# A change to a kernel

A Trainium2 kernel in Tile. Each change is traced through the code before it is run; then its result is given, and at the end why.

## The inputs

From the reference program:

~~~python
D_MODEL = 1024
BATCH = 1
SEQ = 512
DEPTH = 1
SSM_GROUP = 16
SSM_WIDTH = D_MODEL // 2
SSM_GROUPS = SSM_WIDTH // SSM_GROUP
SSM_STATE = 64
CONV_WIDTH = D_MODEL
CONV_K = 3
D_FF = 4 * D_MODEL
NORM_EPS = 1e-6
DT_MIN = 1e-3
DT_MAX = 1e-1
SPLIT_SIZES = (SSM_WIDTH, CONV_WIDTH, CONV_WIDTH, CONV_WIDTH, D_MODEL, D_MODEL)
IN_COLS = sum(SPLIT_SIZES)
SPLIT_POINTS = tuple(int(v) for v in np.cumsum(SPLIT_SIZES)[:-1])
CTX_LEN = 256
GRID_W = 64
MIX_W = D_MODEL
F_W = MIX_W // 2
F_GROUPS = 4
F_GROUP_W = F_W // F_GROUPS
DN_W = MIX_W - F_W
DN_HEADS = 4
DK = DN_W // DN_HEADS
DV = DN_W // DN_HEADS
QK_W = DN_HEADS * DK
V_W = DN_HEADS * DV
CONV_CH = 2 * QK_W + V_W
W_IN = F_W + CONV_CH + V_W + 4 * DN_HEADS
CHUNK = 64
N_GROUPS = 4
EXPERTS_PER_GROUP = 8
N_EXPERTS = N_GROUPS * EXPERTS_PER_GROUP
TOP_K = 2
D_EXPERT = D_MODEL // 2
MOE_BLOCK = 128
EPS = 1e-6
_drawn_inputs = setup_inputs
def setup_inputs(seed=0):
    out = dict(first_inputs(seed))
    for name, value in second_inputs(seed + 1).items():
        if name != "x":
            out[name + "_2"] = value
    return out
def setup_inputs(seed=0):
    import zlib
    import numpy as np
    out = dict(_drawn_inputs(seed))
    spreads = {}
    factors = {'lam_re': 64.0,
     'lam_im': 30.208,
     'log_dt': 28.752,
     'ssm_b_re': 39.779,
     'ssm_b_im': 31.544,
     'ssm_c_re': 38.712,
     'ssm_c_im': 40.552,
     'conv_b': 4.546,
     'norm_mlp_g': 2.725,
     'ctx_2': 5.347,
     'c_ctx_2': 8.0,
     'b_mod_2': 4.131,
     'norm1_g_2': 7.313,
     'onorm_g_2': 8.0,
     'norm2_g_2': 4.418,
     'b_group_2': 8.0,
     'b_router_2': 25.938,
     'final_g_2': 8.456}
    for name, (base, spread) in spreads.items():
        noise = np.random.default_rng([zlib.crc32(name.encode()), seed]).standard_normal(out[name].shape)
        drawn = base * np.exp(spread * noise) if base else spread * noise
        out[name] = __import__('jax').numpy.asarray(drawn.astype(out[name].dtype))
    for name, factor in factors.items():
        out[name] = (out[name] * factor).astype(out[name].dtype)
    return out
~~~

## The kernel

This version passes the check below. Parts that the changes do not touch are left out, as marked.

~~~python
import math
import numpy as np
from contextlib import ExitStack
from functools import partial
import concourse.bass as bass
from concourse import mybir
F32 = mybir.dt.float32
F32R = mybir.dt.float32r
BF16 = mybir.dt.bfloat16
I32 = mybir.dt.int32
AF = mybir.ActivationFunctionType
ALU = mybir.AluOpType
PSUM = bass.MemoryType.PSUM
P = 128
D = 1024
T = 512
# ... lines 17 to 22 left out
INLINE = 2
# ... lines 24 to 27 left out
def consts_np():
    f32 = np.float32
    p = np.arange(P)
    q = p % 64
    j64 = np.arange(64)
    j32 = np.arange(32)
    parts = {}
    parts["ident"] = np.eye(P)
    same = (p[:, None] // 64) == (p[None, :] // 64)
    parts["triF"] = same & (p[:, None] <= p[None, :])
    parts["triB"] = same & (p[:, None] >= p[None, :])
    parts["same"] = same
    parts["triS"] = p[:, None] < p[None, :]
    parts["mS0"] = j64[None, :] < q[:, None]
    parts["mS1"] = j64[None, :] > q[:, None]
    parts["mI0"] = j64[None, :] >= q[:, None]
    parts["mI1"] = j64[None, :] <= q[:, None]
    odd = (p // 32) % 2
    parts["qm"] = np.stack([odd - 1.0, -1.0 * odd, 1.0 - odd, odd], 1)
    parts["pm"] = np.stack([(p // 16) % 2 == 0, (p // 16) % 2 == 1], 1)
# ... lines 48 to 54 stand in the diff
        cols += v.shape[1]
    out["c_pack"] = np.concatenate([v.astype(f32) for v in parts.values()], 1)
    def cs(num, den):
        a = 2 * np.pi * ((num % den).astype(np.float64)) / den
        return np.cos(a).astype(f32), np.sin(a).astype(f32)
    c, s = cs(p[:, None] * p[None, :], P)
    out["c_dft1"] = np.concatenate([c, s], 1)
    t = np.arange(256)
    d2 = np.zeros((P, 2, 2, 2, 256), f32)
# ... lines 64 to 71 left out
class Kern:
    def __init__(self, tc, es, ins):
# ... lines 74 to 76 left out
        self.chunk = 0
# ... lines 78 to 81 left out
    def pool(self, name, bufs=1, space=None, es=None, **kw):
        es = es or self.es
        if space is None:
            return es.enter_context(self.tc.tile_pool(name=name, bufs=bufs, **kw))
        return es.enter_context(self.tc.tile_pool(name=name, bufs=bufs, space=space, **kw))
# ... lines 87 to 97 left out
    def weights(self, w, r0, kt, c0, cols):
# ... lines 99 to 102 left out
        for c in range(0, cols, P):
            H = self.wp.tile([P, 8, P], F32R, tag="wh", bufs=2, name=self.nm("wh"))
            L = self.wp.tile([P, 8, P], F32R, tag="wl", bufs=2, name=self.nm("wl"))
            nc.scalar.copy(H[:, :kt], W[:, :kt, c:c + P])
            self.lsub.tensor_sub(L[:, :kt], W[:, :kt, c:c + P], f(H[:, :kt]))
            yield H, L
    def accH(self, ps, H, aH, aL, k, sl=slice(None)):
        self.nc.tensor.matmul(ps, H[:, k], aH[:, k, sl], start=(k == 0), stop=False)
        self.nc.tensor.matmul(ps, H[:, k], aL[:, k, sl], start=False, stop=False)
    def acc3(self, ps, H, L, aH, aL, kt, sl=slice(None), begun=False):
# ... lines 113 to 117 left out
    def dense(self, w, aH, aL, consume, c0, ncols, r0=0, kt=8, fill=0, begun=()):
        m = 0
        for c in range(c0, c0 + ncols, 256):
            for H, L, *b in begun[m:] or self.weights(w, r0, kt, c, 256):
                ps = b[0] if b else self.pp.tile([P, T], F32, tag="acc", bufs=3, name=self.nm("acc"))
# ... lines 123 to 126 left out
    def split(self, src, H, L):
        self.nc.scalar.copy(H, src)
        self.nc.vector.tensor_sub(L, src, f(H))
    def rsqrt(self, out, v, w, q, scale, eps):
        V = self.nc.vector
        V.tensor_scalar(w, v, scale * 64 / 9, eps * 64 / 9, op0=ALU.mult, op1=ALU.add)
        V.tensor_scalar(out.bitcast(I32), w.bitcast(I32), -0.5, 1597463007.0, op0=ALU.mult, op1=ALU.add)
# ... lines 134 to 136 left out
        V.scalar_tensor_tensor(out, q, 5.0, out, op0=ALU.add, op1=ALU.mult)
        V.tensor_mul(q, out, out)
        V.scalar_tensor_tensor(q, q, -4.5 / 64, w, op0=ALU.mult, op1=ALU.mult)
        V.scalar_tensor_tensor(out, q, 1.5, out, op0=ALU.add, op1=ALU.mult)
# ... lines 141 to 144 left out
    def spread(self, ps, r, nt):
        nc = self.nc
        pt = self.pp.tile([P, T], F32, tag="tp", bufs=1, name=self.nm("tp"))
        nc.tensor.transpose(pt[:nt, :P], r, self.ident)
        rt = self.cp.tile([4, P], F32, tag="rt", bufs=2, name=self.nm("rt"))
        nc.vector.tensor_copy(rt[:nt], pt[:nt, :P])
        for t in range(nt):
            nc.tensor.matmul(ps[:, t * P:(t + 1) * P], self.ident[:nt, t:t + 1].broadcast_to([nt, P]), rt[:nt],
# ... lines 153 to 155 left out
    def exp_small(self, pool, out, x, shape, tag):
# ... lines 157 to 160 left out
        ki = pool.tile(shape, I32, tag=tag + "i", name=self.nm("ei"))
# ... lines 162 to 179 left out
    def setup(self):
# ... lines 181 to 189 left out
        ni = COFF["ident"][1]
        assert COFF["ident"][0] == 0
        nc.gpsimd.dma_start(pk[:, :ni], ins["c_pack"][:, :ni])
        self.c = {k: pk[:, o:o + n] for k, (o, n) in COFF.items()}
        self.ident = self.c["ident"]
# ... lines 195 to 197 left out
    def vectors(self):
# ... lines 199 to 218 left out
        ni = COFF["ident"][1]
# ... lines 220 to 226 left out
        pt = self.pp.tile([P, T], F32, tag="tp", bufs=1, name=self.nm("tp"))
        nc.tensor.transpose(pt[:, :32], lr, self.ident[:32, :32])
        nc.vector.tensor_copy(self.lam, pt[:, :32])
        tes.close()
    def transpose(self, out, in_, eng=None):
        nc = self.nc
        pt = self.pp.tile([P, T], F32, tag="tp", bufs=1, name=self.nm("tp"))
        nc.tensor.transpose(pt[:, :P], in_, self.ident)
        (eng or nc.vector).tensor_copy(out, pt[:, :P])
# ... lines 236 to 240 left out
    def to_cols(self, xt, take):
        for k in range(KD):
            pt = self.pp.tile([P, T], F32, tag="acc", bufs=3, name=self.nm("acc"))
            for t in range(4):
                self.nc.tensor.transpose(pt[:, t * P:(t + 1) * P], xt[:, t, k * P:(k + 1) * P], self.ident)
# ... lines 246 to 264 left out
    def s5_prep(self, kp, sp):
# ... lines 266 to 272 left out
        for g2 in range(2):
            src = ins["log_dt"][0].rearrange("(j g) -> g j", g=2)[g2:g2 + 1, :]
            nc.sync.dma_start(ldt[64 * g2:64 * g2 + 64, :], src.to_broadcast([64, 16]))
        V = nc.vector
# ... lines 277 to 281 left out
        V.tensor_scalar(k, k, MAGIC, None, op0=ALU.subtract)
# ... lines 283 to 289 left out
        V.tensor_scalar(q, r, 0.25, None, op0=ALU.mult)
# ... lines 291 to 295 left out
        V.scalar_tensor_tensor(s4, s4, 1.0, q, op0=ALU.add, op1=ALU.mult)
# ... lines 297 to 301 left out
        V.tensor_scalar(c4, c4, 1.0, None, op0=ALU.add)
# ... lines 303 to 331 left out
        abB = ab.unsqueeze(1).broadcast_to(FS)
        V.tensor_tensor(fa, abB, f(ph).unsqueeze(2).broadcast_to(FS), op=ALU.mult)
        V.tensor_scalar(fb, fa, MAGIC, MAGIC, op0=ALU.add, op1=ALU.subtract)
        V.tensor_sub(fa, fa, fb)
        V.tensor_tensor(fb, abB, pl.unsqueeze(2).broadcast_to(FS), op=ALU.mult)
# ... lines 337 to 348 left out
        qrB, qiB = (a.unsqueeze(2).broadcast_to(BS) for a in (qr, qi))
# ... lines 350 to 373 left out
    def s5(self, sp, u, zH, zL):
        nc = self.nc
        V, G = nc.vector, nc.gpsimd
        S = [P, T]
        def t(tag, bufs=1):
            return sp.tile(S, F32, tag=tag, bufs=bufs, name=self.nm(tag))
        st = {}
        for j in range(16):
            fr = t("fr")
            n = t("m1")
            V.tensor_tensor(fr.rearrange("p (a b) -> p a b", b=16),
                            self.fa[:, j, :32].unsqueeze(2).broadcast_to([P, 32, 16]),
# ... lines 386 to 435 left out
    def block1(self):
        nc, ins = self.nc, self.ins
        V, A = nc.vector, nc.scalar
        B = [P, KD, T]
# ... lines 440 to 465 left out
        cH = ap_.tile(B, F32R, tag="D", name="cH")
        cL = ap_.tile(B, F32R, tag="E", name="cL")
        cw, cb = self.v["conv_w"], self.v["conv_b"]
# ... lines 469 to 507 left out
        lp = tp = self.pool("late", es=aes)
# ... lines 509 to 511 left out
            s = tp.tile([P, T], F32, tag="sg", bufs=2, name=self.nm("sg"))
# ... lines 513 to 520 left out
        mH = ap_.tile(B, F32R, tag="D", name="mH")
        mL = ap_.tile(B, F32R, tag="E", name="mL")
        def take_gs(m, ps):
            s = tp.tile([P, T], F32, tag="sg", bufs=2, name=self.nm("sg"))
# ... lines 525 to 528 left out
        self.dense(w_in, xH, xL, take_gs, 3584, D, fill=1)
# ... lines 530 to 533 left out
        self.hT = hT = hp.tile(B, F32, tag="hT", name="hT")
# ... lines 535 to 548 left out
                s = tp.tile([P, T], F32, tag="sg", bufs=2, name=self.nm("sg"))
# ... lines 550 to 564 left out
            fH = ap_.tile(B, F32R, tag="D", name=self.nm("fH"))
            fL = ap_.tile(B, F32R, tag="E", name=self.nm("fL"))
            def take_f(m, ps):
                r = tp.tile([P, T], F32, tag="sg", bufs=2, name=self.nm("sg"))
# ... lines 569 to 573 left out
                ps = self.pp.tile([P, T], F32, tag="acc", bufs=3, name=self.nm("acc"))
                nc.tensor.matmul(ps, self.ones, sq, start=True, stop=True)
                w = tp.tile([P, T], F32, tag="sg", bufs=2, name=self.nm("sg"))
# ... lines 577 to 579 left out
                s = tp.tile([P, T], F32, tag="sg", bufs=2, name=self.nm("sg"))
# ... lines 581 to 587 left out
                            s = tp.tile([P, T], F32, tag="sg", bufs=2, name=self.nm("sg"))
# ... lines 589 to 670 left out
    def gates(self, dp, aH, aL, nt, ps=None):
        nc = self.nc
        V, A = nc.vector, nc.scalar
# ... lines 674 to 676 left out
            ps = self.pp.tile([P, T], F32, tag="acc", bufs=3, name=self.nm("acc"))
# ... lines 678 to 680 left out
        pt = self.pp.tile([P, T], F32, tag="tp", bufs=1, name=self.nm("tp"))
# ... lines 682 to 684 left out
        def t_(n):
            return dp.tile(S, F32, tag=n, name=self.nm(n))
# ... lines 687 to 692 left out
        A.activation(e, e, AF.Ln, bias=1.0)
        V.scalar_tensor_tensor(g, gx, 0.0, e, op0=ALU.max, op1=ALU.add)
        V.tensor_tensor(g, g, self.ea.unsqueeze(1).broadcast_to(S), op=ALU.mult)
        V.tensor_scalar(g, g, -1.0, None, op0=ALU.mult)
        return beta, g
    def delta(self, dp, nt, kT, k_tok, v_tok, beta, g, qT, Sb, fresh, E, oT):
        nc = self.nc
        V, A, M = nc.vector, nc.scalar, nc.tensor
# ... lines 701 to 705 left out
        def t_(tag, shape, dt=F32, bufs=1):
            return dp.tile(shape, dt, tag=tag, bufs=bufs, name=self.nm(tag))
# ... lines 708 to 711 left out
        ps = q_("gc")
# ... lines 713 to 721 left out
        V.tensor_tensor(egl, gl_ps, gc, op=ALU.subtract)
# ... lines 723 to 726 left out
        pt = self.pp.tile([P, T], F32, tag="tp", bufs=1, name=self.nm("tp"))
# ... lines 728 to 752 left out
        A.activation(Zf, Zf, AF.Exp, scale=-1.0)
# ... lines 754 to 819 left out
        D = {0: x1[:, :HT], 1: x2[:, HT:NI]}
# ... lines 821 to 828 left out
        for step in range(2):
            res = [q_("cp") for _ in range(nb2)]
            for i in range(NI):
                d, a = divmod(i, HT)
                for par in range(2):
                    src = slice(64 * par + 32 * (1 - d), 64 * par + 32 * (1 - d) + 32)
# ... lines 835 to 857 left out
        for d in range(2):
            u4 = U[:, d].rearrange("p (h t) j -> p h t j", t=nt)
            def sc(a):
# ... lines 861 to 963 left out
        ps = self.pp.tile([P, T], F32, tag="tp", bufs=1, name=self.nm("tp"))
# ... lines 965 to 967 left out
        pt = self.pp.tile([P, T], F32, tag="q", bufs=4, name=self.nm("pt"))
# ... lines 969 to 972 left out
        pt = self.pp.tile([P, T], F32, tag="tp", bufs=1, name=self.nm("tp"))
# ... lines 974 to 978 left out
        pt = self.pp.tile([P, T], F32, tag="tp", bufs=1, name=self.nm("tp"))
# ... lines 980 to 984 left out
        V, A = nc.vector, nc.scalar
# ... lines 986 to 1026 left out
            ps = self.pp.tile([P, T], F32, tag="acc", bufs=3, name=self.nm("acc"))
# ... lines 1028 to 1052 left out
    def x_path(self):
        nc, ins = self.nc, self.ins
        V, A, M, Q = nc.vector, nc.scalar, nc.tensor, nc.gpsimd
        B = [P, KD, T]
        nt = 4
        hT, hp = self.hT, self.hp
# ... lines 1059 to 1068 left out
            return self.pp.tile([P, T], F32, tag="acc", bufs=3, name=self.nm("acc"))
# ... lines 1070 to 1073 left out
        ps = acc_()
# ... lines 1075 to 1083 left out
        r1, e_ = (self.cp.tile([P, 4], F32, name=n) for n in ("r1", "s1"))
# ... lines 1085 to 1087 left out
        first = [(*hl, acc_()) for hl in self.weights(w, 0, 8, 1024, 256)]
# ... lines 1089 to 1108 left out
        def conv(tile_i, ps, out):
# ... lines 1110 to 1118 left out
            for n in range(nt_):
                A.activation(dg[:, n], self.ident, AF.Copy, scale=cols[n])
# ... lines 1121 to 1123 left out
        def behind(i, end):
            last = []
            def take(m, ps):
                y = y_()
                conv(i + m, ps, y)
                if last:
                    end(*last.pop())
                last.append((m, y))
                if m == 3:
                    end(*last.pop())
            return take
        def end_k(m, y):
            A.activation(y, y, AF.Silu)
            self.unit(y, kT[:, m], k_tok, nt, m)
        sq_ = dp.tile([P, 16], F32, name="ssq")
        def end_q(m, y):
            A.activation(qT[:, m], y, AF.Silu)
# ... lines 1141 to 1144 left out
        def end_v(m, y):
            A.activation(y, y, AF.Silu)
            self.tok(y, v_tok, nt, m)
        beta, g = self.gates(dp, xH, xL, nt, gps)
        self.rsqrt(r1, e_, *self.small4()[1:], 1.0 / D, 1e-6)
        pb = self.pp.tile([P, T], F32, tag="q", bufs=4, name=self.nm("bc"))
        self.spread(pb, r1, nt)
        for k in range(KD):
            V.scalar_tensor_tensor(hT[:, k], hT[:, k], gF[:, k:k + 1], pb, op0=ALU.mult, op1=ALU.mult)
        nc.scalar.dma_start(x2d, hT)
        E = hp.tile([P, 8, T], F32, tag="hT", name="E")
        late, Sb = {}, [self.S0]
        def oT_():
            late["o"] = dp.tile([P, 4, T], F32, tag="qT", name="oT")
            Sb.append(dp.tile([P, 8, P], F32, tag="pad0", name="S1"))
# ... lines 1160 to 1166 left out
        def take_z(m, ps):
            A.activation(zd[:, m], ps, AF.Silu)
        takes = {"k": (1024, behind(4, end_k)), "q": (512, behind(0, end_q)), "z": (2048, take_z),
                 "v": (1536, behind(8, end_v))}
        for part in ORDER.split():
            if len(part) == 3:
                c0, take = takes[part[0]]
                m0 = int(part[1])
                self.dense(w, xH, xL, lambda m, ps: take(m0 + m, ps), c0 + P * m0, P * int(part[2]),
                           begun=first if part[:2] == "k0" else ())
# ... lines 1177 to 1188 left out
        self.dense(w, xH, xL, lambda m, ps: A.copy(fT[:, m], ps), 0, 512)
# ... lines 1190 to 1196 left out
        for m in range(4):
# ... lines 1198 to 1202 left out
            for b in range(2):
# ... lines 1204 to 1211 left out
                A.copy(FH[:, 2 * b:2 * b + 2], pv)
# ... lines 1213 to 1238 left out
        on = self.v["onorm_g_2"]
        r, w_, q_ = self.small4(16)
        for t in range(nt):
            sq = y_()
            A.activation(sq, o_tok[:, t], AF.Square)
            V.tensor_reduce(w_[:, 4 * t:4 * t + 4], sq.rearrange("p (h e) -> p h e", h=4), axis=mybir.AxisListType.X,
# ... lines 1245 to 1248 left out
        for t in range(nt):
            o4 = o_tok[:, t].rearrange("p (h e) -> p h e", h=4)
            V.tensor_tensor(o4, o4, r[:, 4 * t:4 * t + 4].unsqueeze(2).broadcast_to([P, 4, P]), op=ALU.mult)
        for h in range(4):
            pt = self.pp.tile([P, T], F32, tag="q", bufs=4, name=self.nm("ot"))
            for t in range(nt):
                M.transpose(pt[:, t * P:(t + 1) * P], o_tok[:, t, h * P:(h + 1) * P], self.ident)
# ... lines 1256 to 1266 left out
        self.acc = rp.tile([P, 4, D], F32, name="x3")
# ... lines 1268 to 1272 left out
        gd = self.dr.tile([2, D], F32, name="gd")
# ... lines 1274 to 1279 left out
        ps = self.pp.tile([P, T], F32, tag="tp", bufs=1, name=self.nm("tp"))
        for k in range(KD):
            M.matmul(ps[:, :36], mx[:, 24 + k:25 + k].broadcast_to([P, P]), self.wr[:, k], start=(k == 0), stop=(k == KD - 1))
        V.tensor_add(self.br, self.br, ps[:, :36])
        V.tensor_tensor(self.wr, self.wr, G2.unsqueeze(2).broadcast_to([P, 8, 36]), op=ALU.mult)
        lt_ps = self.pp.tile([P, T], F32, tag="q", bufs=4, name="lt")
        def take_2(m, ps):
# ... lines 1287 to 1296 left out
            if m % 4 == 3:
                for t in range(4):
                    ps = self.pp.tile([P, T], F32, tag="q", bufs=4, name=self.nm("x3"))
                    for k in range(4):
                        M.transpose(ps[:, k * P:(k + 1) * P], hs[m - 3 + k][:, t * P:(t + 1) * P], self.ident)
                    A.copy(self.acc[:, t, P * (m - 3):P * (m + 1)], ps)
        self.dense(ins["w_out_2"][0], mO, mOl, take_2, 0, D, r0=512, kt=4)
        ps = acc_()
# ... lines 1305 to 1310 left out
    def route(self, lt_ps, r2):
        nc, ins = self.nc, self.ins
        V, A, M = nc.vector, nc.scalar, nc.tensor
        rp = self.rp
        self.xmd = self.dr.tile([T + 1, D], F32, name="xmd")
        es = ExitStack()
        self.ew.append(self.pool("ewb", reuse_waits="tile"))
        self.lp = lp = self.pool("lists")
        self.rank = lp.tile([P, 4, 32], F32, name="rank")
        self.vals = vals = lp.tile([P, 4, 16, 6], F32R, name="vals")
        self.toks = lp.tile([P, 4, 2], F32R, name="toks")
        self.extra = lp.tile([1, 33], I32, name="extra")
        self.both = lp.tile([1, 16], I32, name="both")
# ... lines 1324 to 1328 left out
        for h in range(2):
            A.copy(lt[:, 256 * h:256 * h + 256], lt_ps[64 * h:64 * h + 36, :256])
        lg_ps = self.pp.tile([P, T], F32, tag="tp", bufs=1, name="lg")
        for t in range(4):
            M.transpose(lg_ps[:, 36 * t:36 * t + 36], lt[:, t * P:(t + 1) * P], self.ident[:36, :36])
        for t in range(4):
            A.activation(self.rows[t].rearrange("q (h k p) -> q h k p", h=2, k=4),
                         self.acc[:, t].rearrange("q (h p k) -> q h k p", h=2, k=4), AF.Copy, scale=r2[:, t:t + 1])
# ... lines 1337 to 1341 left out
        def t_(*shape, dt=F32):
            cnt[0] += 1
            return xp.tile([P, *shape], dt, name=f"rt{cnt[0]}")
        L = t_(4, 36)
        V.tensor_tensor(L, lg_ps[:, :144].rearrange("p (t c) -> p t c", c=36),
                        r2.unsqueeze(2).broadcast_to([P, 4, 36]), op=ALU.mult)
        V.tensor_tensor(L, L, self.br.unsqueeze(1).broadcast_to([P, 4, 36]), op=ALU.add)
        X = mybir.AxisListType.X
        iota = self.c["iota"]
        def bc(a, n):
            return a.unsqueeze(2).broadcast_to([P, 4, n])
        def first_max(a, n):
            m, q, pm, oh = t_(4), t_(4, n), t_(4), t_(4, n)
            V.tensor_reduce(m, a, axis=X, op=ALU.max)
            V.tensor_tensor(q, a, bc(m, n), op=ALU.is_equal)
            V.scalar_tensor_tensor(q, q, -100.0, iota[:, :n].unsqueeze(1).broadcast_to([P, 4, n]),
                                   op0=ALU.mult, op1=ALU.add)
            V.tensor_reduce(pm, q, axis=X, op=ALU.min)
            V.tensor_tensor(oh, q, bc(pm, n), op=ALU.is_equal)
            return m, oh
        def softmax(a, m, n):
# ... lines 1363 to 1365 left out
            V.tensor_reduce(s, e, axis=X, op=ALU.add)
# ... lines 1367 to 1369 left out
        def pick(e, oh, n):
            q, s = t_(4, n), t_(4)
            V.tensor_mul(q, e, oh)
            V.tensor_reduce(s, q, axis=X, op=ALU.add)
# ... lines 1374 to 1378 left out
        ogB = og.unsqueeze(3).broadcast_to(S4)
        V.tensor_tensor(el, L[:, :, 4:].rearrange("p t (g e) -> p t g e", g=4), ogB, op=ALU.mult)
        V.tensor_reduce(elg, el.rearrange("p t g e -> p t e g"), axis=X, op=ALU.add)
# ... lines 1382 to 1386 left out
        def spread(a, b):
            V.tensor_tensor(a.rearrange("p t (g e) -> p t g e", g=4), ogB, b.unsqueeze(2).broadcast_to(S4), op=ALU.mult)
        V.tensor_add(oh12, o1, o2)
        spread(mk, oh12)
        V.tensor_copy(self.toks, self.c["tok"].unsqueeze(2).broadcast_to([P, 4, 2]))
        V.tensor_copy(vals[:, :, :, 0], self.c["tok"].unsqueeze(2).broadcast_to([P, 4, 16]))
# ... lines 1393 to 1403 left out
        V.tensor_scalar(ov, ov, MAGIC, MAGIC, op0=ALU.add, op1=ALU.subtract)
        V.tensor_scalar(ov, ov, 0.0, None, op0=ALU.max)
        V.tensor_copy(self.extra[:, :32], ov)
        V.tensor_reduce(q, ov, axis=X, op=ALU.max)
# ... lines 1408 to 1420 left out
        V.tensor_tensor(w12, o1, bc(p1, 8), op=ALU.mult)
        V.tensor_tensor(e2, o2, bc(p2, 8), op=ALU.mult)
# ... lines 1423 to 1425 left out
        v4 = vals.rearrange("p t (b a) v -> p t a b v", a=2)
# ... lines 1427 to 1429 left out
        V.tensor_scalar(tk, self.c["tok"], -float(T), None, op0=ALU.add)
        V.tensor_tensor(d2, s4[:, :, :, 0], s4[:, :, :, 1], op=ALU.add)
        for a in range(2):
            V.scalar_tensor_tensor(v4[:, :, a, :, 1], d2[:, :, a], float(T), bc(tk, 8), op0=ALU.mult, op1=ALU.add)
# ... lines 1434 to 1439 left out
    def moe(self, out):
        nc, ins, tc = self.nc, self.ins, self.tc
        V, A, M = nc.vector, nc.scalar, nc.tensor
        X = mybir.AxisListType.X
        mp = self.pool("moe", reuse_waits="tile")
        pp = self.pool("mps", space=PSUM)
        acc = self.acc
        wg, wu, wd = (ins[f"w_{n}_2"][0] for n in ("gate", "up", "down"))
        iota = self.c["iota"]
        r1 = self.rp.tile([P, 4, 512], F32, tag="h3a", name="moe1")
# ... lines 1450 to 1456 stand in the diff
            return pp.tile([P, 512], F32, tag=tag, bufs=bufs, name=self.nm(tag))
        def expert(i):
            return i % 4 * 8 + i // 4
        def chunk(name, dt=F32):
            c = self.chunk % NW
            self.chunk += 1
            return self.ew[c >= NA].tile([P, 2048], dt, tag=f"ew{c}", name=self.nm(name))
        def load(i):
            e = expert(i)
            ts = []
            for w, k0, n in ((wu, 0, 4), (wg, 0, 4), (wu, 4, 4), (wg, 4, 4), (wd, 0, 2), (wd, 2, 2)):
                tl = chunk("ew")
                if UNGATED < self.chunk <= NW:
                    A.copy(tl[0:1, 0:1], go)
                nc.sync.dma_start(tl.rearrange("p (k c) -> p k c", k=n),
                                  w[e, k0 * P:(k0 + n) * P].rearrange("(k p) c -> p k c" if n == 2 else "(p k) c -> p k c", p=P))
                ts.append(tl.rearrange("p (k c) -> p k c", k=n))
            return ts
        def onehot(p):
            oh = t_("oh", [P, 4, P], F32R, 2, self.lp)
            V.tensor_tensor(oh.rearrange("p t (e s) -> p t e s", e=2),
                            iota[:, :64].unsqueeze(1).unsqueeze(1).broadcast_to([P, 4, 2, 64]),
                            ranks(p).unsqueeze(3).broadcast_to([P, 4, 2, 64]),
                            op=ALU.is_equal)
            return oh
        def per_slot(oh, v):
            pw = p_("cb", 3)
            for t in range(4):
                M.matmul(pw[:, :v.shape[-1]], oh[:, t], v[:, t], start=(t == 0), stop=(t == 3))
            return pw
# ... lines 1487 to 1493 stand in the diff
            return idx
        def listed(pw, n, tag):
            w = t_("wv" + tag, [P, 2, 3], F32, 4)
            V.tensor_scalar(w[:, :, 0:3:2], pw[:, 0:2].unsqueeze(1).broadcast_to([P, 2, 2]), float(T), None, op0=ALU.add)
            V.tensor_reduce(w[:, :, 1], pw[:, 2:6].rearrange("p (e v) -> p e v", e=2), axis=X, op=ALU.add)
            for b in range(0, P, 2 * n):
                V.tensor_copy(w[b + n:b + 2 * n, 0], w[b:b + n, 0])
                V.tensor_copy(w[b:b + n, 1], w[b + n:b + 2 * n, 1])
# ... lines 1502 to 1518 stand in the diff
            return w, targets(w, 64, "")
        def columns():
            for hf in range(2):
                ps = p_("xt", 2)
                for k in range(4):
                    kk = 4 * hf + k
                    M.transpose(ps[:, k * P:(k + 1) * P], xt[:, kk * P:(kk + 1) * P], self.ident)
                for k in range(4):
# ... lines 1527 to 1533 stand in the diff
                if k >= start:
                    for fn in between[:3 if k < 6 else 1 if k == 6 else 0]:
                        fn()
                        between.remove(fn)
# ... lines 1538 to 1553 stand in the diff
            dn = p_("dn", 1)
            for q in range(4):
                for j in range(2):
                    M.matmul(dn[64 * j:64 * j + 64], hT[:, q], ws[4 + q // 2][:, q % 2, 512 * j:512 * j + 512],
                             start=(q == 0), stop=(q == 3), tile_position=(0, 64 * j), skip_group_check=True)
            self.turn = 4 - self.turn
            y = r1[:, self.turn]
            V.scalar_tensor_tensor(y, dn, wsl, m5, op0=ALU.mult, op1=ALU.mult)
            return y
        def down(ws, hT, wsl, idf, yy, tag=""):
            y = outputs(ws, hT, wsl)
            for j in range(2):
                cs = slice(512 * j, 512 * j + 512)
                a, b = slice(64 * j, 64 * j + 64), slice(64 - 64 * j, P - 64 * j)
                A.copy(yy[a, cs], y[a])
                V.tensor_sub(yy[b, cs], y[a], f(yy[a, cs]))
            oT = t_("oh" + tag, [P, T], F32R) if tag else t_("oh", [P, T], F32R, 2, self.lp)
            V.tensor_scalar(oT, iota, idf, None, op0=ALU.is_equal)
            return oT, yy
        def combined(es):
            def part(j, t):
                cs = slice(512 * j, 512 * j + 512)
                ps = p_("cb", 3)
                for n, (oT, yy) in enumerate(es):
                    M.matmul(ps, oT[:, t * P:(t + 1) * P], yy[:, cs], start=(n == 0), stop=(n == len(es) - 1))
                V.tensor_add(acc[:, t, cs], acc[:, t, cs], ps)
            return [partial(part, j, t) for j in range(2) for t in range(4) if es]
        def places(rank, o, n, tag):
            oh = t_("oh" + tag, [P, 4, P], F32R)
            ne = rank.shape[2]
            rk = t_("rk" + tag, [P, 4, ne])
            V.tensor_scalar(rk, rank, -float(o), None, op0=ALU.add)
            S_ = [P, 4, ne, n]
            for r in range(0, P, ne * n):
                V.tensor_tensor(oh[:, :, r:r + ne * n].rearrange("p t (e s) -> p t e s", e=ne),
                                iota[:, :n].unsqueeze(1).unsqueeze(1).broadcast_to(S_),
                                rk.unsqueeze(3).broadcast_to(S_), op=ALU.is_equal)
# ... lines 1591 to 1597 stand in the diff
                M.transpose(ps[:, 64 * k:64 * k + 64], xt1[r:r + 64, k * P:k * P + P], self.ident[r:r + 64, r:r + 64])
            return ps
        def normed(ps, xb):
            S_ = [P, 8, 64]
            V.tensor_tensor(xb, ps.rearrange("p (k s) -> p k s", k=8), self.gs[:, 0].unsqueeze(2).broadcast_to(S_), op=ALU.mult)
            V.tensor_tensor(xb, xb, self.gs[:, 1].unsqueeze(2).broadcast_to(S_), op=ALU.add)
            return xb
        def block_up(ws, xb, h):
            gu = p_("dn", 1)
            for k in range(8):
                for o in range(4):
                    j, c = divmod(o, 2)
                    M.matmul(gu[32 * o:32 * o + 32, :256], xb[:, k, 32 * h:32 * h + 32],
                             ws[2 * (k // 4) + j][:, k % 4, 256 * c:256 * c + 256],
                             start=(k == 0), stop=(k == 7), tile_position=(0, 32 * o), skip_group_check=True)
            sb, hb = (t_(n, [P, 256])[:64] for n in ("sb", "hb"))
            A.activation(sb, gu[64:, :256], AF.Silu)
            V.tensor_mul(hb, gu[:64, :256], sb)
            return hb
        def block_down(ws, w, hb, h, sx):
            pt = p_("tr", 1)
            for c in range(2):
                M.transpose(pt[:, c * 64:c * 64 + 64], hb[:, c * P:c * P + P], self.ident[:64, :64])
            hT = t_("hTb", [P, 4, 32])
            V.tensor_copy(hT.rearrange("p (c h) s -> p h c s", h=2), pt[:, :P].rearrange("p (h c s) -> p h c s", h=2, c=2))
            dn = p_("dn", 1)
            for q in range(4):
                for o in range(4):
                    M.matmul(dn[32 * o:32 * o + 32, :256], hT[:, q], ws[4 + q // 2][:, q % 2, 256 * o:256 * o + 256],
# ... lines 1627 to 1629 left out
            if sx is not None:
                scatter(sx, yb, 4)
                return
            yH = t_("hb", [P, 256], F32R)
            A.copy(yH, yb)
            for o in range(4):
                cs, a = slice(256 * o, 256 * o + 256), slice(32 * o, 32 * o + 32)
                A.copy(yyb[32 * h:32 * h + 32, cs], yb[a])
                V.tensor_sub(yyb[64 + 32 * h:96 + 32 * h, cs], yb[a], f(yH[a]))
        def more(p, pw):
            idx, w = index(pw, "1"), listed(pw, 32, "1")
            at = t_("at", [P, 1], bufs=3)
            V.tensor_scalar(at, pw[:, 0:1], float(T), None, op0=ALU.add)
            nx = nc.values_load(self.both[0:1, p:p + 1], min_val=0, max_val=28,
                                engines=[mybir.EngineType.Pool])
# ... lines 1645 to 1653 stand in the diff
            gather(xt1[64:], far[0][:, h:h + 1])
# ... lines 1655 to 1663 stand in the diff
            return nc.values_load(self.extra[0:1, e:e + 1], min_val=0, max_val=14, **kw)
        def longer(i, ws, nx, first, xb, far):
            w, sx = first[0], first[2]
            if sx is not None:
                sx = sx[:, i % 2:i % 2 + 1]
            with tc.If(nx > 0):
                with tc.If(nx > 1) as more_:
                    hb = block_up(ws, xb, i % 2)
                    wide_up(ws)
                    block_down(ws, w[:, i % 2], hb, i % 2, sx)
                    wide_down(ws, far[1][:, i % 2])
                    with ExitStack() as ies:
                        for b in range(1, INLINE):
                            ies.enter_context(tc.If(nx > 1 + 2 * b))
                            far = further(per_slot(places(ranks(i // 2), 96 + 64 * b, 64, "b"), vals(i // 2)))
                            rows2(far, i % 2)
                            wide_up(ws)
                            wide_down(ws, far[1][:, i % 2])
                with more_.Else():
                    block_down(ws, w[:, i % 2], block_up(ws, xb, i % 2), i % 2, sx)
# ... lines 1684 to 1686 left out
        with tc.high_priority():
            ohs = [onehot(p) for p in range(2)]
            pw = per_slot(ohs[0], self.toks)
            gather(xt, index(pw, ""))
            go = t_("go", [1, 1])
            A.copy(go, xt[0:1, 0:1])
        w0 = listed(per_slot(ohs[0], vals(0)), 64, "")
        wv = [(w0, targets(w0, 64, ""))]
        nc.scalar.dma_start(m5[:64], self.mod5[:, :512].to_broadcast([64, 512]))
        nc.scalar.dma_start(m5[64:], self.mod5[:, 512:].to_broadcast([64, 512]))
# ... lines 1697 to 1699 left out
        yyb, yx = t_("yyb", [P, D], F32R), t_("rows3", [P, D], F32R, pool=self.rp)
        for j in range(2):
            V.tensor_scalar(yyb[:, 512 * j:512 * j + 512], iota, 0.0, None, op0=ALU.mult)
            A.activation(xt1[:, 512 * j:512 * j + 512], iota, AF.Copy, scale=0.0)
        columns()
        oh1, oh2 = places(ranks(0), 64, 32, "b"), places(ranks(0), 96, 64, "2")
        firsts, far = [], None
        def ahead():
            nonlocal far
# ... lines 1709 to 1715 stand in the diff
            if h == 0 and p < 14:
                oh = onehot(p + 2)
# ... lines 1718 to 1750 stand in the diff
                else:
                    pw2 = per_slot(oh2, vals(p + 1))
            w, sx = wv[p]
            if p < 15:
# ... lines 1755 to 1761 stand in the diff
            elif i == 29:
# ... lines 1763 to 1796 stand in the diff
                cs = slice(512 * j, 512 * j + 512)
                parts[4 * j + t]()
                A.activation(sq[:, cs], acc[:, t, cs], AF.Square, accum_out=s2[:, t, j:j + 1])
            if t % 2:
                ss, r, w, q = (mp.tile([P, 2], F32, name=f"f{n}{t}") for n in "srwq")
                V.tensor_add(ss, s2[:, t - 1:t + 1, 0], s2[:, t - 1:t + 1, 1])
                self.rsqrt(r, ss, w, q, 1.0 / D, 1e-6)
                rr[t - 1], rr[t] = r[:, 0:1], r[:, 1:2]
        for t in range(4):
            a = acc[:, t]
            if t == 0:
                A.activation(a, a, AF.Copy, scale=rr[t])
                nc.gpsimd.tensor_tensor(a, a, fg, op=ALU.mult)
            else:
                V.scalar_tensor_tensor(a, a, rr[t], fg, op0=ALU.mult, op1=ALU.mult)
            (nc.sync, nc.scalar)[t % 2].dma_start(out[t * P:(t + 1) * P, :], a)
    def run(self, out):
        self.ppes = ExitStack()
# ... lines 1815 to 1821 stand in the diff
        self.ppes.close()
        self.moe(out)
_INS = ["x", "norm_mix_g", "w_in", "b_in", "lam_re", "lam_im", "log_dt", "ssm_b_re", "ssm_b_im", "ssm_c_re",
        "ssm_c_im", "ssm_d", "w_glu_a", "w_glu_b", "conv_w", "conv_b", "w_conv_out", "w_out", "norm_mlp_g", "w_ff1",
        "w_ff2", "norm_final_g", "c_2", "ctx_2", "c_ctx_2", "w_mod_2", "b_mod_2", "norm1_g_2", "w_in_2", "conv_w_2",
        "a_log_2", "dt_bias_2", "onorm_g_2", "w_out_2", "norm2_g_2", "w_group_2", "b_group_2", "w_router_2",
# ... lines 1828 to 1832 left out
def kernel(**inputs):
# ... lines 1834 to 1838 left out
    data = {n: np.ascontiguousarray(inputs[n]) for n in _INS}
    data.update(CONSTS)
    for name, a in data.items():
        arrays[f"in_{name}_dram"] = a
        ins[name] = nc.dram_tensor(f"in_{name}_dram", a.shape, mybir.dt.from_np(a.dtype), kind="ExternalInput").ap()
# ... lines 1844 to 1848 left out
~~~

## The check

Each version is built for the chip and then run in the instruction-level simulator with its race detector on. The run must end, and the outputs must be finite and agree with the reference within bounds. A version can fail by a data race, a semaphore race, a deadlock, NaN or inf, wrong values, a read of memory that it has not written, or a refusal by the build. The simulator fills memory that was never written with NaN and refuses most reads of bytes that still belong to an earlier tile. Tile gives a tile its slot at its first write; tiles of one tag take their slots in the order in which the code first writes them, while other ready work may be reordered; a deadlock over slots is found when the kernel is built. The race detector takes semaphore waits and drains, with what follows from them, as order. Queue order serves between TensorE's matmuls and transposes, except in the row-tile case below; on another engine it does not order a compute instruction's write after an earlier compute instruction's read, whatever the distance. It also counts as data races, when nothing orders them, two engines on one PSUM bank and 32-partition quadrant, reads included; two matmuls from different row tiles of one tiling mode into one bank and quadrant; and two Pool instructions in which different Q7 cores both read or both write the same 16 partitions, the cores being counted from each operand's start partition. A wait on an engine's compute instruction covers its earlier compute instructions. Most reads of SBUF or PSUM bytes last written under another tensor's name are refused, padding included.

## Change 1, to the kernel above

~~~diff
--- before.py
+++ after.py
@@ -48,7 +48,7 @@
     parts["ab"] = np.tile(np.concatenate([np.arange(32) * 16, np.arange(16)]), (P, 1))
     parts["iota"] = np.tile(np.arange(T), (P, 1))
     parts["tok"] = np.stack([p + P * t - T for t in range(4)], 1)
-    parts["sc"] = np.stack([4 * T + p // 64, 2 * (p % 64), 8 * T + p // 32, 4 * (p % 32)], 1)
+    parts["sc"] = np.stack([4 * T + p // 64, 8 * T + p // 32], 1)
     out, off, cols = {}, {}, 0
     for k, v in parts.items():
         off[k] = (cols, v.shape[1])
@@ -1450,7 +1450,7 @@
         yr = self.rp.tile([P, 2, D], F32R, tag="h3b", name="moey")
         xt, xs, xt1 = (self.rp.tile([P, D], F32, tag=f"rows{t}", name=f"moe2{t}") for t in range(3))
         xs = xs.rearrange("p (k s) -> p k s", k=8)
-        m5, sg, hid = r1[:, 0], r1[64:, 2], r1[:64, 2]
+        m5 = r1[:, 0]
         def t_(tag, shape, dt=F32, bufs=1, pool=mp):
             return pool.tile(shape, dt, tag=tag, bufs=bufs, name=self.nm(tag))
         def p_(tag, bufs):
@@ -1487,7 +1487,7 @@
         def gather(out_, idx):
             nc.gpsimd.indirect_dma_start(
                 out=out_, out_offset=None, in_=self.xmd,
-                in_offset=bass.IndirectOffsetOnAxis(ap=idx, axis=0))
+                in_offset=bass.IndirectOffsetOnAxis(ap=idx, axis=0), bounds_check=T - 1, oob_is_err=False)
         def index(pw, tag):
             idx = t_("idx" + tag, [P, 1], I32, 2, self.lp)
             V.tensor_scalar(idx, pw[:, 0:1], float(T), None, op0=ALU.add)
@@ -1502,17 +1502,16 @@
             return w
         def targets(w, n, tag):
             m = P // n
-            base, own = (self.c["sc"][:, m - 2 + i:m - 1 + i] for i in range(2))
-            q, a = (t_(x + tag, [P, 2]) for x in ("tq", "ta"))
+            a = t_("ta" + tag, [P, 2])
             sx = t_("sx" + tag, [P, 2], I32, 4)
-            V.scalar_tensor_tensor(q, w[:, :, 2], float(T), own.broadcast_to([P, 2]), op0=ALU.is_equal, op1=ALU.mult)
             V.tensor_scalar(a, w[:, :, 2], -float(T), float(m), op0=ALU.add, op1=ALU.mult)
-            V.scalar_tensor_tensor(sx, a, base, q, op0=ALU.add, op1=ALU.add)
+            V.tensor_scalar(sx, a, self.c["sc"][:, m // 2 - 1:m // 2], None, op0=ALU.add)
             return sx
         def scatter(sx, src, m):
             nc.gpsimd.indirect_dma_start(
                 out=self.yd.rearrange("r (m c) -> (r m) c", m=m),
-                out_offset=bass.IndirectOffsetOnAxis(ap=sx, axis=0), in_=src, in_offset=None)
+                out_offset=bass.IndirectOffsetOnAxis(ap=sx, axis=0), in_=src, in_offset=None,
+                bounds_check=2 * T * m - 1, oob_is_err=False)
         def fetch(pw):
             gather(xt, index(pw, ""))
             w = listed(pw, 64, "")
@@ -1527,7 +1526,7 @@
                     kk = 4 * hf + k
                     A.activation(xs[:, kk], ps[:, k * P:(k + 1) * P], AF.Identity, scale=self.gs[:, 0, kk:kk + 1],
                                  bias=self.gs[:, 1, kk:kk + 1])
-        def gate_up(ws, xs, s0, tag="gu", bufs=1, between=(), start=4):
+        def gate_up(ws, xs, s0, gh, tag="gu", bufs=1, between=(), start=4):
             gu = p_(tag, bufs)
             between = list(between)
             for k in range(8):
@@ -1538,16 +1537,16 @@
                 for j in range(2):
                     M.matmul(gu[64 * j:64 * j + 64], xs[:, k, s0:s0 + 64], ws[2 * (k // 4) + j][:, k % 4],
                              start=(k == 0), stop=(k == 7), tile_position=(0, 64 * j), skip_group_check=True)
-            A.activation(sg, gu[64:], AF.Silu)
-            V.tensor_mul(hid, gu[:64], sg)
+            A.activation(gh[64:], gu[64:], AF.Silu)
+            V.tensor_mul(gh[:64], gu[:64], gh[64:])
             for fn in between:
                 fn()
-        def hidden(first=V.tensor_copy):
+        def hidden(gh, put=V.tensor_copy):
             pt = p_("tr", 1)
             for q in range(4):
-                M.transpose(pt[:, q * 64:(q + 1) * 64], hid[:, q * P:(q + 1) * P], self.ident[:64, :64])
+                M.transpose(pt[:, q * 64:(q + 1) * 64], gh[:64, q * P:(q + 1) * P], self.ident[:64, :64])
             hT = t_("hT", [P, 4, 64])
-            for q, put in ((0, first), (2, V.tensor_copy)):
+            for q in (0, 2):
                 put(hT[:, q:q + 2], pt[:, 64 * q:64 * q + 128].rearrange("p (k s) -> p k s", k=2))
             return hT
         def outputs(ws, hT, wsl):
@@ -1591,7 +1590,8 @@
             return oh
         def ranks(p):
             return self.rank[:, :, expert(2 * p):expert(2 * p) + 9:8]
-        xb1 = r1[:, 3].rearrange("p (k s) -> p k s", k=8)
+        gh, gh2 = r1[:, 2], t_("gh2", [P, 512])
+        xb1 = t_("xb1", [P, 8, 64])
         def prepare(r):
             ps = p_("xt", 2)
             for k in range(8):
@@ -1645,9 +1645,9 @@
             with tc.If(nx > 0):
                 gather(xt1[:64], idx[:64])
             return w, at, targets(w, 32, "1") if p < 15 else None
-        def further(pw):
-            w = listed(pw, 64, "2")
-            idx = t_("idx2", [64, 2], I32, 2, self.lp)
+        def further(pw, tag="2"):
+            w = listed(pw, 64, tag)
+            idx = t_("idx" + tag, [64, 2], I32, 2, self.lp)
             V.tensor_copy(idx, w[:64, :, 0])
             return idx, w
         def rows2(far, h):
@@ -1655,9 +1655,9 @@
         def vals(p):
             return self.vals[:, :, p]
         def wide_up(ws):
-            gate_up(ws, normed(prepare(64), t_("xb2", [P, 8, 64])), 0, "cb", 3)
+            gate_up(ws, normed(prepare(64), t_("xb2", [P, 8, 64])), 0, gh2, "cb", 3)
         def wide_down(ws, w):
-            for fn in combined([down(ws, hidden(), w[:, 1:2], w[:, 0:1], yx, "b")]):
+            for fn in combined([down(ws, hidden(gh2), w[:, 1:2], w[:, 0:1], yx, "b")]):
                 fn()
         def length(i, **kw):
             e = expert(i)
@@ -1709,7 +1709,25 @@
             wv.append(fetch(per_slot(ohs[1], vals(1))))
             firsts.append(more(0, per_slot(oh1, vals(0))))
             far = further(per_slot(oh2, vals(0)))
-        pair = []
+        def read_back(tl, t):
+            for j in range(2):
+                V.tensor_add(acc[:, t], acc[:, t], tl[:, j])
+        def longest():
+            last = 1 + 2 * INLINE
+            with tc.If(most > last):
+                for i in range(32):
+                    nx = length(i)
+                    with tc.If(nx > last):
+                        ws = load(i)
+                        rc = t_("rc", [P, 4, 2])
+                        V.tensor_scalar(rc, ranks(i // 2), -32.0 * last, None, op0=ALU.add)
+                        with tc.For_i(last, nx, 2):
+                            V.tensor_scalar(rc, rc, -64.0, None, op0=ALU.add)
+                            far = further(per_slot(places(rc, 0, 64, "b"), vals(i // 2)), "3")
+                            rows2(far, i % 2)
+                            wide_up(ws)
+                            wide_down(ws, far[1][:, i % 2])
+        pair, back = [], []
         nx = length(0, engines=engs)
         for i in range(32):
             p, h = divmod(i, 2)
@@ -1718,33 +1736,33 @@
             ws = load(i)
             if i == 31:
                 for t in range(4):
-                    tl = chunk("yd").rearrange("p (c d) -> p c d", c=2)
-                    nc.sync.dma_start(tl, self.yd[:2 * T].rearrange("(c t p) d -> t p c d", c=2, p=P)[t])
-                    for j in range(2):
-                        V.tensor_add(acc[:, t], acc[:, t], tl[:, j])
+                    if t == 3:
+                        longest()
+                    back.append(chunk("yd").rearrange("p (c d) -> p c d", c=2))
+                    nc.sync.dma_start(back[t], self.yd.rearrange("(c t p) d -> t p c d", c=2, p=P)[t])
+                for t in range(2):
+                    read_back(back[t], t)
             if i:
                 with tc.If(length(i, engines=[mybir.EngineType.Pool]) > 1):
                     rows2(far, h)
             if h and p < 15:
                 oh2 = places(ranks(p + 1), 96, 64, "2")
-            if h == 0 and 0 < p < 15:
-                oh1 = places(ranks(p + 1), 64, 32, "b")
-            gate_up(ws, xs, 64 * h, between=combined(pair) if i == 31 else [] if i else [ahead],
-                    start=4 if i else 1)
+            gate_up(ws, xs, 64 * h, gh, between=[] if i else [ahead], start=4 if i else 1)
             if i == 0:
                 with tc.If(length(0, engines=[mybir.EngineType.Pool]) > 1):
                     rows2(far, 0)
-                oh1 = places(ranks(1), 64, 32, "b")
+                xb = normed(prepare(0), xb1)
             nx0, nx = nx, length(i + 1, engines=engs) if i < 31 else None
-            pw = pw1 = pw2 = None
-            if h == 0:
+            longer(i, ws, nx0, firsts[p], xb, far)
+            if h == 0 and p < 15:
+                oh1 = places(ranks(p + 1), 64, 32, "b")
+            pw = pw1 = pw2 = ps = None
+            if h and p < 15:
+                columns()
                 ps = prepare(0)
-            else:
-                if p < 15:
-                    columns()
                 if p < 14:
                     pw = per_slot(oh, vals(p + 2))
-            hT = hidden(V.tensor_copy if h else A.copy)
+            hT = hidden(gh, A.copy)
             if p < 15:
                 if h == 0:
                     pw1 = per_slot(oh1, vals(p + 1))
@@ -1755,7 +1773,7 @@
                 scatter(sx[:, h:h + 1], outputs(ws, hT, w[:, h, 1:2]), 2)
             else:
                 pair.append(down(ws, hT, w[:, h, 1:2], w[:, h, 0:1], yr[:, h]))
-            if h == 0:
+            if ps:
                 xb = normed(ps, xb1)
             if pw:
                 wv.append(fetch(pw))
@@ -1763,34 +1781,20 @@
                 nc.scalar.dma_start(xt, ins["final_g_2"].rearrange("(a d) -> a d", a=1).to_broadcast([P, D]))
             if pw1:
                 firsts.append(more(p + 1, pw1))
-            now = far
             if pw2:
                 far = further(pw2)
-            if i == 31:
+            if i == 29:
                 most = nc.values_load(self.extra[0:1, 32:33], min_val=0, max_val=14)
-            longer(i, ws, nx0, firsts[p], xb, now)
             if i == 31:
                 ob = t_("oh2", [P, T], F32R)
                 V.tensor_scalar(ob, iota, firsts[p][1], None, op0=ALU.is_equal)
                 pair.append((ob, yyb))
+                for t in range(2, 4):
+                    read_back(back[t], t)
         mes.close()
-        last = 1 + 2 * INLINE
-        with tc.If(most > last):
-            for i in range(32):
-                nx = length(i)
-                with tc.If(nx > last):
-                    ws = load(i)
-                    rc = t_("rc", [P, 4, 2])
-                    V.tensor_scalar(rc, ranks(i // 2), -32.0 * last, None, op0=ALU.add)
-                    with tc.For_i(last, nx, 2):
-                        V.tensor_scalar(rc, rc, -64.0, None, op0=ALU.add)
-                        far = further(per_slot(places(rc, 0, 64, "b"), vals(i // 2)))
-                        rows2(far, i % 2)
-                        wide_up(ws)
-                        wide_down(ws, far[1][:, i % 2])
         fg, sq = xt, xs.rearrange("p k s -> p (k s)")
         s2 = mp.tile([P, 4, 2], F32, name="s2")
-        parts = combined(pair[1:])
+        parts = combined(pair)
         rr = [None] * 4
         for t in range(4):
             for j in range(2):
@@ -1815,7 +1819,7 @@
         self.es.enter_context(self.ppes)
         self.dr = self.pool("dram", space=bass.MemoryType.DRAM)
         self.mod5 = self.dr.tile([1, D], F32, name="mod5")
-        self.yd = self.dr.tile([2 * T + 64, D], F32, name="yd")
+        self.yd = self.dr.tile([2 * T, D], F32, name="yd")
         self.setup()
         self.block1()
         self.x_path()
~~~

### Trace

1. The hunks, in order.
 - `sc` shrinks from four columns to two.
 - `sg`/`hid` become `gh = r1[:, 2]`, beside a new `gh2` of 2 KiB per partition. `xb1` moves out of `r1[:, 3]` into its own 2 KiB tile.
 - `gather` gains `bounds_check=T - 1`. `scatter` gains `2 * T * m - 1`. `yd` loses its 64 spare rows, and `targets` loses `q`.
 - `gate_up` and `hidden` take `gh`.
 - `further` takes a tag, with "3" new.
 - `longest()` is moved from after the loop to i = 31, between the third and fourth `yd` chunk. `read_back` is split: t = 0, 1 early, t = 2, 3 late.
 - `longer` moves ahead of `hidden`. `columns`/`prepare(0)` both run at h = 1. `most` is loaded at i = 29. `combined(pair)` all runs at the end.

2. `sc` indices. `self.c["sc"][:, m // 2 - 1:m // 2]` gives column 0 for m = 2 (`4 * T + p // 64`) and column 1 for m = 4 (`8 * T + p // 32`). An empty slot has `w[:, :, 2]` equal to T, so a = 0 and the target is 2048 or more at m = 2 (bound 2047), 4096 or more at m = 4 (bound 4095). Both lie just past the bound and are dropped. The smaller `yd` is consistent with that.

3. `gather` on an empty slot. `idx` is T = 512, past 511, so the row is skipped and the old row stays. `xt1` is zeroed by `A.activation(xt1[:, ...], iota, AF.Copy, scale=0.0)`. That comes before `ahead`, so its rows are defined. For `xt` the first writer printed is `gather(xt, index(pw, ""))`. If pair 0 has fewer than 64 tokens for an expert, those rows of `xt` keep old bytes up to `M.transpose(... xt ...)` in `columns`. Lines 1684 to 1686 are left out, so whether something clears `xt` is not visible. What the old rows do at run time remains open here.

4. Operand legality. `V.tensor_mul(gh[:64], gu[:64], gh[64:])` has one PSUM input and one SBUF input, so there is no pair of SBUF inputs in different quadrants; the Trainium skill's VectorE page limits only the pair. `A.activation(gh[64:], gu[64:], AF.Silu)` stays on its own partitions. Two `gate_up` calls now use two buffers, so `wide_up` inside `longer` writes `gh2` and leaves `gh` alive for the later `hidden(gh, A.copy)`. That is the purpose of the second buffer, and the order holds.

5. `xb` lifetime. At i = 0, `xb = normed(prepare(0), xb1)` follows `gate_up` with `ahead`, which emitted `more(0, ...)`; `longer(0)` then reads it. At i = 1, `longer(1)` reads the same `xb`, and only afterwards are `ps = prepare(0)` and `normed(ps, xb1)` emitted, from the rows that `more(1, ...)` gathered at i = 0. At i = 29 the values for pair 15 are made, and i = 30, 31 use them. `y = r1[:, self.turn]` no longer can meet `xb1`. The order closes.

6. PSUM tag "xt" with two buffers. At h = 1 `columns` takes two tiles, and `prepare(0)` takes a third as soon as the first has been read by the ScalarE activations. Its own tile is read by `normed`, with no "xt" tile asked for in between. No cycle arises here.

7. `oh1` moves below `longer`. `places(..., "b")` writes tag "ohb", which `wide_down` in `longer` also uses. At h = 0 it is now written after `longer` and read by `per_slot(oh1, ...)` before the next `longer`. That is sound, and arguably why it was moved.

8. `far`. At i = 0 `far` comes from `ahead`. `pw2` exists only at h = 1 and `further(pw2)` runs after `longer`, so removing `now` is harmless.

9. The ring of weight chunks at i = 31. `chunk` takes `c = self.chunk % NW` and tag `f"ew{c}"`. `ws = load(i)` runs first, so six slots hold the weights of expert 31. Three `yd` chunks follow for t = 0, 1, 2. At t = 3 `longest()` is traced, and it calls `ws = load(i)` for 32 experts: 192 further chunks at build time, whatever `most` holds at run time. Each chunk is 2048 × 4 = 8 KiB per partition, so with 224 KiB no more than 28 can exist. The ring therefore wraps inside `longest` and asks for every tag again, including the six of `load(31)` and the three of `back`.

10. Can those slots be free by then? Question: which readers must finish before `longest` may take them? `back[0]` and `back[1]` are read by `for t in range(2): read_back(back[t], t)` after the loop, and `back[2]` near the end of the trip. Those reads might in principle be pulled forward as ready work. The six tiles of `load(31)` are read by `gate_up(ws, xs, 64 * h, gh, ...)`, by `longer(i, ws, ...)` and by `outputs(ws, ...)`, all later in the code.

11. Is reordering a way out for `ws`? `longer(31)` reads `ws` inside `tc.If(nx > 0)`, and its `wide_down` ends in `V.tensor_add(acc[:, t, cs], acc[:, t, cs], ps)`. `longest` also adds into `acc`, and both use `gh2`, `yx` and the "xb2" tag, with `longest` first. So `longer(31)` cannot precede `longest`: it reads `acc` that `longest` writes, and its tiles of shared tags come later. `longest` is a single unit under `tc.If(most > last)`, so its first expert or two cannot be split off. `longest` waits for release of `load(31)`'s slots; that release waits for `longer(31)`; that waits for `longest`. The cycle does not depend on data. `back[2]`'s add into `acc`, also traced after `longest`, closes a second cycle the same way.

12. The old place: `longest` stood after the whole loop, when every `ws` reader had already been traced. The move removed that property.

13. The remaining places. `most` loaded at i = 29 precedes its use at i = 31. `pair` has three entries at the end; the "oh" slots of `lp` (two) hold i = 30 and 31 and nothing asks for a third. SBUF grows by about 4 KiB plus small tiles; the total cannot be formed from the printed lines.

14. Weighing. The slot cycle around `load(31)` and `longest` is certain and would be met when the kernel is built. The skipped `xt` rows of step 3 could show only in simulation and rest on unseen lines. The forecast is a deadlock over the weight-chunk slots.

Verdict before the run: it deadlocks (chance of passing: 10 in 100).

### Result

The version deadlocked.

~~~text
DeadlockException: Deadlock detected!
Tile ew_3659_23864 (needed by I-23708, BassTileConditionalBlock from kernel.py::1717) is waiting for a slot of tag 'ew6' of pool 'ewb' (bufs=1); all of that tag's slots are held by ew_3623_23690.
If the tiles on a line above must be live at the same time, raise bufs= for their tag or give some of them another tag.
  line 1849, in kernel: with tile.TileContext(nc) as tc:
~~~

## Trying a fix

Steps 9 to 11: holder `ew_3623_23690` is a `load(31)` chunk in `ew6`. `ew_3659_23864` is a `longest` chunk, needed by I-23708, line 1717's `tc.If(most > last)`. Calling `longest` after every `ws` and `back` reader breaks the cycle. The `xt` rows of step 3 that the bounded gather skips are cleared too.

~~~diff
--- before.py
+++ after.py
@@ -1688,4 +1688,6 @@
             ohs = [onehot(p) for p in range(2)]
             pw = per_slot(ohs[0], self.toks)
+            for j in range(2):
+                A.activation(xt[:, 512 * j:512 * j + 512], iota, AF.Copy, scale=0.0)
             gather(xt, index(pw, ""))
             go = t_("go", [1, 1])
@@ -1737,6 +1739,4 @@
             if i == 31:
                 for t in range(4):
-                    if t == 3:
-                        longest()
                     back.append(chunk("yd").rearrange("p (c d) -> p c d", c=2))
                     nc.sync.dma_start(back[t], self.yd.rearrange("(c t p) d -> t p c d", c=2, p=P)[t])
@@ -1793,4 +1793,5 @@
                     read_back(back[t], t)
         mes.close()
+        longest()
         fg, sq = xt, xs.rearrange("p k s -> p (k s)")
         s2 = mp.tile([P, 4, 2], F32, name="s2")
~~~

Every reader of `load(31)` and of the four `back` tiles is now traced before `longest` asks for their slots, so the ring can wrap. The three entries of `pair` stay live across it, but `longest` asks for neither "oh" nor "oh2". The clear zeroes the `xt` rows that the bounded gather skips. A race in the moved `longer`, hidden by the deadlock, remains the main risk. Chance of passing: 66 in 100.

The patched version passed the check.

The pass confirms that the slot cycle is gone and that the total fits; the patched version was not run on a chip. The patch cures the fault and gives up one part of the change, the early place of `longest()`. The `xt` clear guesses at left-out lines: step 3 left the skipped rows open, no run showed a fault from them, and that hunk was not tested alone.

## Why change 1 failed

Tiles of one tag share its `bufs` slots, each released only after all accessors of the tile that holds it, and an `If` block is scheduled as one unit. Such a block can therefore take no slot whose last reader must follow it. The kernel before the change was protected by place: the same loads stood after the main loop, with every reader of the weights already traced.

On a chip. The build stops while the instructions are being ordered, so no program exists and nothing reaches a chip.

The trace in hindsight. Steps 9 to 11 decided it; 32 × 6 = 192 and 224 / 8 = 28 recount correctly.

Step 10 is false at "Those reads might in principle be pulled forward": `read_back(back[t], t)` for t = 0, 1 adds into `acc[:, t]` and is traced after `longest()`, whose `combined` adds into `acc` for all four t. Those two chunks are as stuck as `back[2]`.

On step 3, the patched version writes `xt` before the bounded gather, so its run does not tell whether the skipped rows mattered. Step 13 left the space total open; the patched version fits.

To carry over. When a block that takes slots from a rotating ring of tags is moved earlier, count its requests over all unrolled trips and check that it never asks for a slot whose last use is traced after it and must wait for it.
